# Modulated transformer layer: rotary attention and gated depthwise convolution branches

A Trainium2 kernel in Tile, and a series of changes to it. Each change is traced through the code, then its result is given.

The kernel normalises and modulates the tokens, projects them into query, key, value, gate and convolution streams, and runs attention for pairs of query tiles. Most fp32 matmul operands are split into a high and a low F32R part, and matmuls sum the partial products in PSUM. The scores of two query tiles lie in the five banks of `s5`. Per tile, `op_q` writes scores, `op_ma` and `op_mb` form the negated row maximum in `nm`, and `op_ex` takes the exponential with that column as bias. Tile tracks most dependencies and slots, but for `s5` the function `s_deps` replaces tracked edges between PE, DVE and ACT by the listed `needs`.

## The inputs

The reference program's inputs, by name, type and shape:

~~~text
x: float32 [1, 1024, 1024]
c: float32 [1, 1024]
ctx: float32 [1, 256, 1024]
c_ctx: float32 [1024]
w_mod: float32 [1, 1024, 3072]
b_mod: float32 [1, 3072]
norm_w: float32 [1, 1024]
w_in: float32 [1, 1024, 2816]
q_norm_w: float32 [1, 64]
k_norm_w: float32 [1, 64]
conv_w: float32 [1, 31, 512]
conv_b: float32 [1, 512]
conv_ln_w: float32 [1, 512]
conv_ln_b: float32 [1, 512]
w_pw: float32 [1, 512, 512]
b_pw: float32 [1, 512]
w_out: float32 [1, 1024, 1024]
~~~

## The kernel

This version passes the check below. Parts that the changes do not touch are left out, as marked.

~~~python
from contextlib import ExitStack
import numpy as np
import concourse.bass as bass
import concourse.tile as tile
from concourse import mybir
from concourse.masks import make_identity
F32 = mybir.dt.float32
F32R = mybir.dt.float32r
BF16 = mybir.dt.bfloat16
AF = mybir.ActivationFunctionType
ALU = mybir.AluOpType
AX = mybir.AxisListType
PSUM = bass.MemoryType.PSUM
DRAM = bass.MemoryType.DRAM
P = 128
D = 1024
S = 1024
CTX = 256
NK = 8
DH = 64
KEYS = S + CTX
NKT = KEYS // P
CW = 31
PAD = (CW - 1) // 2
EPS = 1e-6
Q0, K0, ZA0, A0, G0, ZC0 = 0, 512, 768, 1280, 1792, 2304
ORDER = {
    "qa00": 0.0, "qb00": 1.04, "ma00": 2.04, "mb00": 2.2, "ex00": 3.76, "qa01": 3.85, "qb01": 4.53,
    "ma01": 4.67, "qa10": 4.92, "mb01": 5.68, "ex01": 6.68, "ma10": 7.84, "qb10": 7.85, "tr00": 9.04,
    "hi00": 9.12, "mb10": 9.25, "qa11": 10.61, "tr01": 10.82, "lo00": 11.28, "ex10": 11.29,
    "ra01": 11.91, "ma11": 11.95, "qb11": 12.11, "mb11": 12.21, "tr02": 12.52, "ra02": 12.61, "tr03": 12.72,
    "ex11": 13.94, "tr04": 14.13, "hi01": 14.29, "ra03": 15.32, "hi02": 15.33, "rz0": 15.73,
    "lo01": 16.12, "hi04": 16.52, "tr10": 16.57, "lo04": 16.94, "hi10": 17.07, "lo10": 17.18, "tr11": 17.88,
    "tr12": 18.15, "lo02": 18.2, "ra11": 18.85, "ra12": 19.38, "hi11": 19.67, "tr13": 19.76, "pv00": 19.87,
    "hi12": 19.92, "pv01": 19.97, "gs0": 19.98, "tr14": 20.25, "hi03": 20.45, "ra13": 20.56, "lo03": 21.12,
    "hi14": 22.35, "lo14": 23.44, "pv02": 23.58, "pv03": 24.18, "lo11": 25.13, "pv04": 25.21, "ol0": 25.34,
    "lo12": 25.5, "ad0": 26.34, "hi13": 26.94, "pv10": 27.39, "pv11": 27.57, "lo13": 28.72, "rz1": 29.84,
    "pv12": 30.43, "pv13": 30.65, "gs1": 30.74, "pv14": 31.13, "ol1": 32.16, "gt": 32.99, "ad1": 33.15, "mu": 33.33,
    "mh": 35.48, "ml": 36.74,
}
PERIOD = 13.4
ORDER0 = "qa00"
QTAG = {1: "acc", 2: "t", 3: "acc"}
QP = (-2.0, -1.99), (3.9, 3.91), (7.09, 7.19)
QN = 1.32, 7.57, 8.5
QS = 6.0, 11.0, 13.45
QT = 4.0
TAP, AHEAD = 1.33, 3.0
NPT = 0, 5, 5, 5
MODE = "DRRRD"
TAIL = 15 * PERIOD
CLOSE = 14
LN = 21.19, 23.45, 23.51, 27.61, 30.37, 30.38
SILU = 24.23
FIN = [], [(0, 0)], [(0, 1)], [(0, 2), (0, 3), (0, 4)]
OA = 23.31, 25.5, 31.35
WP = 8
MODF = 3
TLO = ['dp', 'pp', 'pp', 'dd', 'dd', 'dd', 'pd', 'dd']
START = (
    "L0 X0 L1 Q0 C0 W0 X1 Q1 L2 D0 Q2 R2 R0 L3 L4 Q3 R3 S0 | R1 C1 P00 P10 U00 W1 Q5 D1 M00 Q6 Q7 Q4 U10 R5 R4 R6 "
    "P20 R7 C2 M10 T3 P01 P11 V D2 U01 M01 P21 U11 C3 L5 M11 T4 D3 U20 C4 T5 U21 M21 M20 D4 L6 P30 U30 M30 C5 S1 "
    "P31 D5 T6 U31 L7 M31 P40 P50 U40 P41 M40 U41 C6 T7 D6 U50 M41 C7 P60 P51 D7 U51 U60 M50 P61 U61 M60 M51 P70 "
    "U70 P71 M61 U71 M70 M71"
)
class Layer:
    def __init__(self, ctx, tc, a):
        self.tc, self.nc, self.a = tc, tc.nc, a
        pool = lambda name, **kw: ctx.enter_context(tc.tile_pool(name=name, **kw))
        self.cst = pool("cst", bufs=1)
        self.big = pool("big", bufs=34)
        self.e5 = pool("e5", bufs=4)
        self.wk = pool("wk", bufs=8)
        self.sm = pool("sm", bufs=6)
        self.dram = pool("dram", bufs=1, space=DRAM)
        self.conv_queue, self.tap_queue = [], []
        self.t_pe = self.t_dve = 0.0
    def b4(self, shape, name, dt=F32):
        return self.big.tile(shape, dt, tag="b", name=name)
    def w2(self, shape, name, dt=F32):
        return self.wk.tile(shape, dt, tag="w", name=name)
    def small(self, shape, name, tag, bufs=4):
        return self.sm.tile(shape, F32, tag=tag, name=name, bufs=bufs)
    def bank(self, tag, name, dt=F32):
        raise NotImplementedError
    def split(self, hi, lo, src, hi_on="act", lo_on="dve"):
        nc = self.nc
        if hi_on == "act":
            nc.scalar.activation(hi, src, AF.Copy)
        else:
            nc.vector.tensor_copy(out=hi, in_=src)
        eng = nc.gpsimd if lo_on[0] == "p" else nc.vector
        eng.tensor_sub(out=lo, in0=src, in1=hi.bitcast(F32))
    def rstd(self, out, ss, scale):
        nc = self.nc
        n = out.shape[1]
        nc.vector.tensor_scalar(out=out, in0=ss, scalar1=scale, scalar2=EPS, op0=ALU.mult, op1=ALU.add)
        nc.gpsimd.tensor_tensor(out=out, in0=out, in1=self.mhalf[:, 0:n], op=ALU.pow)
    def pace(self, pe, dve):
        self.t_pe += pe
        for _ in range(round(pe / 5)):
            if self.tap_queue:
                self.tap_queue.pop(0)[1]()
        while self.conv_queue and self.t_dve + TAP <= self.t_pe + AHEAD:
            self.conv_queue.pop(0)()
            self.t_dve += TAP
        self.t_dve = max(self.t_dve, self.t_pe) + dve
    def setup(self):
        nc, a, cst = self.nc, self.a, self.cst
        row = lambda ap, n: ap.rearrange("o (r f) -> (o r) f", f=P)[0:n]
        crow = self.w2([16, P], "crow")
        brow = self.w2([24, P], "brow")
        nc.sync.dma_start(out=crow[0:8], in_=row(a["c"], 8))
        nc.scalar.dma_start(out=crow[8:16], in_=a["c_ctx"].rearrange("(r f) -> r f", f=P))
        nc.scalar.dma_start(out=brow[0:16], in_=row(a["b_mod"], 16))
        nc.scalar.dma_start(out=brow[16:24], in_=row(a["norm_w"], 8))
        self.ident = ident = cst.tile([P, P], F32, name="ident")
        make_identity(nc, ident)
        self.identr = cst.tile([P, P], F32R, name="identr")
        nc.vector.tensor_copy(out=self.identr, in_=ident)
        self.mhalf = cst.tile([P, 16], F32, name="mhalf")
        nc.gpsimd.memset(self.mhalf, -0.5)
        self.ones = cst.tile([P, P], F32, name="ones")
        nc.gpsimd.memset(self.ones, 1.0)
        pc = self.bank("t", "pc")
        nc.tensor.transpose(out=pc[:, 0:16], in_=crow, identity=ident[0:16, 0:16])
        self.sc = sc = cst.tile([P, 16], F32, name="sc")
        nc.scalar.activation(sc, pc[:, 0:16], AF.Silu)
        self.chl = chl = cst.tile([P, NK, 4], F32R, name="chl")
        cv = chl.rearrange("p k (s w) -> p w s k", w=2)
        scv = sc.rearrange("p (s k) -> p s k", s=2)
        nc.vector.tensor_copy(out=cv[:, 0], in_=scv)
        nc.vector.tensor_sub(out=cv[:, 1], in0=scv, in1=cv[:, 0].bitcast(F32))
        pb = self.bank("t", "pb")
        nc.tensor.transpose(out=pb[:, 0:24], in_=brow, identity=ident[0:24, 0:24])
        self.bcol = bcol = cst.tile([P, 24], F32, name="bcol")
        nc.vector.tensor_copy(out=bcol[:, 0:8], in_=pb[:, 0:8])
        nc.vector.tensor_scalar(out=bcol[:, 8:16], in0=pb[:, 8:16], scalar1=1.0, scalar2=None, op0=ALU.add)
        nc.vector.tensor_copy(out=bcol[:, 16:24], in_=pb[:, 16:24])
        self.modc = cst.tile([P, NK, 4], F32, name="modc")
    def vectors(self):
        nc, a, cst = self.nc, self.a, self.cst
        row = lambda ap, n: ap.rearrange("o (r f) -> (o r) f", f=P)[0:n]
        vrow = self.w2([16, P], "vrow")
        cwrow = self.w2([CW, 512], "cwrow")
        for i, n in enumerate(("conv_b", "conv_ln_w", "conv_ln_b", "b_pw")):
            nc.sync.dma_start(out=vrow[4 * i:4 * i + 4], in_=row(a[n], 4))
        nc.sync.dma_start(out=cwrow, in_=a["conv_w"].rearrange("o w c -> (o w) c"))
        pw = self.bank("t", "pcw")
        for b in range(4):
            nc.tensor.transpose(out=pw[:, b * 32:b * 32 + CW], in_=cwrow[:, b * P:(b + 1) * P],
                                identity=self.ident[0:CW, 0:CW])
        nc.tensor.transpose(out=pw[:, 128:144], in_=vrow, identity=self.ident[0:16, 0:16])
        self.cw = cst.tile([P, 4, 32], F32, name="cw")
        nc.vector.tensor_copy(out=self.cw[:, :, 0:CW],
                              in_=pw[:, 0:128].rearrange("p (b w) -> p b w", w=32)[:, :, 0:CW])
        self.vcol = cst.tile([P, 16], F32, name="vcol")
        nc.vector.tensor_copy(out=self.vcol, in_=pw[:, 128:144])
    def tables(self):
        nc, a, cst = self.nc, self.a, self.cst
        wq = cst.tile([P, DH], F32, name="wq")
        self.wkn = wk = cst.tile([P, DH], F32, name="wkn")
        nc.sync.dma_start(out=wq, in_=a["q_norm_w"].partition_broadcast(P))
        nc.sync.dma_start(out=wk, in_=a["k_norm_w"].partition_broadcast(P))
        cs = self.b4([P, 2, 8, DH], "cs")
        nc.sync.dma_start(out=cs, in_=a["rope"].rearrange("s (t p) d -> p s t d", p=P))
        nc.vector.tensor_scalar(out=wq, in0=wq, scalar1=1.0 / 8.0, scalar2=None, op0=ALU.mult)
        self.tq = self.b4([P, 2, 8, DH], "tq")
        self.tk = self.b4([P, 2, 8, DH], "tk")
        for t, w in ((self.tk, wk), (self.tq, wq)):
            nc.gpsimd.tensor_mul(out=t.rearrange("p s t d -> p (s t) d"), in0=cs.rearrange("p s t d -> p (s t) d"),
                                 in1=w.unsqueeze(1).broadcast_to([P, 16, DH]))
    def w_stage(self, src, cols, name, h):
        st = self.b4([P, 4, 256], f"{name}s{h}")
        o = 0
        for c0, w in cols:
            self.nc.sync.dma_start(out=st[:, :, o:o + w],
                                   in_=src[h * 512:(h + 1) * 512, c0:c0 + w].rearrange("(k p) n -> p k n", p=P))
            o += w
        return st
    def w_split(self, st, name, shape=(P, 4, 256), **on):
        hi = self.b4(list(shape), f"{name}h", F32R)
        lo = self.b4(list(shape), f"{name}l", F32R)
        self.split(hi, lo, st, **on)
        return hi, lo
    def load_w(self, src, cols, name, **on):
        hl = []
        for h in range(2):
            st = self.w_stage(src, cols, name, h)
            hl.append(self.w_split(st, f"{name}{h}", **on))
        return [x[0] for x in hl], [x[1] for x in hl]
    def mod_load(self, j):
        nc = self.nc
        wm = self.a["w_mod"][0]
        cols = [(j * P, P), (D + j * P, P)]
        if j >= MODF:
            self.wms[j] = [self.w_stage(wm, cols, f"wm{j}", h) for h in range(2)]
            return
        self.wms[j] = []
        for h in range(2):
            st = self.e5.tile([P, 4, 256], F32, tag="e", name=f"wm{j}{h}")
            for i, (c0, w) in enumerate(cols):
                nc.sync.dma_start(out=st[:, :, i * P:(i + 1) * P],
                                  in_=wm[h * 512:(h + 1) * 512, c0:c0 + w].rearrange("(k p) n -> p k n", p=P))
            self.wms[j].append(st)
    def mod_split(self, j):
        hl = [self.w_split(st, f"wm{j}{h}", lo_on=TLO[j][h]) for h, st in enumerate(self.wms[j])]
        self.wms[j] = [x[0] for x in hl], [x[1] for x in hl]
    def mod_mm(self, j):
        nc = self.nc
        parts = j >= MODF
        n = 4 if parts else 2
        self.rows = rows = self.bank("m", f"mrow{j}")
        ws = self.wms.pop(j)
        scv = self.sc.rearrange("p (s k) -> p s k", s=2)
        for k in range(NK):
            for i, w in enumerate(ws if parts else (ws,)):
                nc.tensor.matmul(rows[0:n, 0:256], lhsT=self.chl[:, k, :] if parts else scv[:, :, k],
                                 rhs=w[k // 4][:, k % 4, :], start=k == 0 and i == 0,
                                 stop=k == NK - 1 and (i == 1 or not parts))
# ... lines 221 to 244 left out
        def load(k):
            ws.append(self.b4([P, D], f"wg{k}"))
            nc.sync.dma_start(out=ws[k], in_=a["w_mod"][0, k * P:(k + 1) * P, 2 * D:3 * D])
        def add(k):
            if k == 0:
                nc.vector.tensor_scalar(out=acc, in0=ws[k], scalar1=self.sc[:, 0:1], scalar2=None, op0=ALU.mult)
            else:
                nc.vector.scalar_tensor_tensor(out=acc, in0=ws[k], scalar=self.sc[:, k:k + 1], in1=acc, op0=ALU.mult,
                                               op1=ALU.add)
        def total():
            self.gb = self.b4([P, D], "gb")
            nc.sync.dma_start(out=self.gb, in_=a["b_mod"][:, 2 * D:3 * D].partition_broadcast(P))
            for h in range(2):
                ps = self.bank("t", f"gps{h}")
                sl = slice(h * 512, (h + 1) * 512)
                nc.tensor.matmul(ps, lhsT=self.ones, rhs=acc[:, sl], start=True, stop=True)
                nc.vector.tensor_add(out=self.gb[:, sl], in0=ps, in1=self.gb[:, sl])
        return [lambda k=k: (load(k), add(k)) for k in range(NK)] + [total]
    def load_tokens(self, src, n, name):
        xs = []
        for t in range(n):
            x = self.b4([P, D], f"{name}{t}")
            self.nc.sync.dma_start(out=x, in_=src[t * P:(t + 1) * P, :])
            xs.append(x)
        return xs
    def norm_stats(self, x):
        junk = self.wk.tile([P, D], BF16, tag="w", name="junk")
        ss = self.small([P, 1], "ss", "ss")
        self.nc.scalar.activation(junk, x, AF.Square, accum_out=ss)
        r = self.small([P, 1], "rs", "rs")
        self.rstd(r, ss, 1.0 / D)
        return r
    def norm_tokens(self, xs):
        for x in xs:
            r = self.norm_stats(x)
            self.nc.vector.tensor_scalar(out=x, in0=x, scalar1=r, scalar2=None, op0=ALU.mult)
        return xs
    def turn_x(self, j, h):
        self.tp[j, h] = tp = self.bank("t", f"xt{j}{h}")
        for i in range(4):
            self.nc.tensor.transpose(out=tp[:, i * P:(i + 1) * P], in_=self.xs[h * 4 + i][:, j * P:(j + 1) * P],
                                     identity=self.ident)
    def make_u(self, j, h):
        if h == 0:
            self.uh.append(self.b4([P, S], f"uh{j}", F32R))
            self.ul.append(self.b4([P, S], f"ul{j}", F32R))
        u = self.w2([P, 512], f"u{j}{h}")
        self.nc.scalar.activation(u, self.tp[j, h], AF.Identity, bias=self.modc[:, j, 0:1], scale=self.modc[:, j, 2:3])
        sl = slice(h * 512, (h + 1) * 512)
        self.split(self.uh[j][:, sl], self.ul[j][:, sl], u, hi_on="dve", lo_on=("dve", "pool")[h])
# ... lines 295 to 315 left out
    def mm_T(self, acc, w, c, k, first, last, halves=(0, 1)):
        nc = self.nc
        hs, ls = w
        wh, wl = hs[k // 4][:, k % 4, c:c + P], ls[k // 4][:, k % 4, c:c + P]
        steps = [(wh, self.uh), (wh, self.ul), (wl, self.uh)]
        for i, (ww, uu) in enumerate(steps):
            for h in halves:
                nc.tensor.matmul(acc[h], lhsT=ww, rhs=uu[k][:, h * 512:(h + 1) * 512],
                                 start=first and i == 0, stop=last and i == 2)
    def proj_T(self, w, c, name):
        acc = [self.bank("acc", f"{name}{h}") for h in range(2)]
        for k in range(NK):
            self.mm_T(acc, w, c, k, k == 0, k == NK - 1)
        return acc
    def proj_tok(self, w, g, name, ctx=False, tag="acc"):
        acc = self.bank(tag, name)
        for t in range(2):
            self.mm_tok(acc, w, g, t, ctx)
        return acc.rearrange("p (t n) -> p t n", t=2)
    def mm_tok(self, acc, w, g, t, ctx=False):
        hs, ls = w
        for k in range(NK):
            if ctx:
                uh, ul = (u[k // 4][:, k % 4, t * P:(t + 1) * P] for u in (self.ch, self.cl))
            else:
                sl = slice((2 * g + t) * P, (2 * g + t + 1) * P)
                uh, ul = self.uh[k][:, sl], self.ul[k][:, sl]
            wh, wl = hs[k // 4][:, k % 4, :], ls[k // 4][:, k % 4, :]
            for i, (x, y) in enumerate(((uh, wh), (uh, wl), (ul, wh))):
                self.nc.tensor.matmul(acc[:, t * 256:(t + 1) * 256], lhsT=x, rhs=y, start=k == 0 and i == 0,
                                      stop=k == NK - 1 and i == 2)
    def glu(self, b, pa, pg):
        nc = self.nc
        up = self.e5.tile([P, S + 2 * PAD], F32, tag="e", name=f"up{b}")
# ... lines 350 to 358 left out
        def tap2(w):
            if w == CW - npt:
                st["y2"] = self.b4([P, S], f"yz{b}")
            for o in (0, 512):
                y2 = st["y2"][:, o:o + 512]
                if w == CW - npt:
                    nc.scalar.activation(y2, up[:, w + o:w + o + 512], AF.Identity, scale=cw[:, w:w + 1], bias=bias)
                else:
                    t = self.w2([P, 512], f"ct{b}{w}{o}")
                    nc.scalar.activation(t, up[:, w + o:w + o + 512], AF.Copy, scale=cw[:, w:w + 1])
                    nc.gpsimd.tensor_add(out=y2, in0=y2, in1=t)
        def tap(w):
            if w == 0:
                while self.tap_queue and self.tap_queue[0][0] == b:
                    self.tap_queue.pop(0)[1]()
                st["y"] = self.py.tile([P, S], F32, tag="y", name=f"yp{b}") if b < 3 else self.b4([P, S], f"y{b}")
# ... lines 375 to 390 left out
    def silu_zc(self, b, acc):
        nc = self.nc
        z = self.b4([P, S], f"zc{b}")
        for h in range(2):
            nc.scalar.activation(z[:, h * 512:(h + 1) * 512], acc[h], AF.Silu)
        nc.sync.dma_start(out=self.zc_d[:, b, :], in_=z)
    def ln_stats(self, g, t):
        nc = self.nc
        if t == 0:
            self.ns[g] = self.e5.tile([P, 2, 512], F32, tag="e", name=f"n{g}")
# ... lines 401 to 407 left out
        nc.vector.bn_stats(out=st, in_=n)
        self.mv[g, t] = mv = self.small([P, 3], "bmv", "bmv")
        nc.vector.bn_aggr(out=mv[:, 0:2], in_=st)
        self.rstd(mv[:, 2:3], mv[:, 1:2], 1.0)
    def ln_norm(self, g):
        for t in range(2):
            n, mv = self.ns[g][:, t], self.mv[g, t]
            self.nc.vector.tensor_scalar(out=n, in0=n, scalar1=mv[:, 0:1], scalar2=mv[:, 2:3], op0=ALU.subtract,
                                         op1=ALU.mult)
    def ln_swish(self, g):
        nc = self.nc
        self.zcr[g] = self.b4([P, 4, 256], f"zcr{g}")
        nc.sync.dma_start(out=self.zcr[g], in_=self.zc_d[:, :, g * 256:(g + 1) * 256])
        sh = self.b4([P, 4, 256], f"sh{g}", F32R)
        sl = self.b4([P, 4, 256], f"sl{g}", F32R)
        for bb in range(2):
            tp = self.bank("t", f"nt{g}{bb}")
            s = self.w2([P, 2, 256], f"s{g}{bb}")
            for i in range(2):
                b = 2 * bb + i
                for t in range(2):
                    nc.tensor.transpose(out=tp[:, i * 256 + t * P:i * 256 + (t + 1) * P],
                                        in_=self.ns[g][:, t, b * P:(b + 1) * P], identity=self.ident)
                nc.scalar.activation(s[:, i], tp[:, i * 256:(i + 1) * 256], AF.Silu,
                                     bias=self.vcol[:, 8 + b:9 + b], scale=self.vcol[:, 4 + b:5 + b])
            self.split(sh[:, 2 * bb:2 * bb + 2], sl[:, 2 * bb:2 * bb + 2], s)
        self.s[g] = sh, sl
    def pointwise(self, g, wp):
# ... lines 436 to 439 left out
        for ob in range(2):
            acc = self.pw_bank(g, ob)
            m = self.w2([P, 2, 256], f"m{g}{ob}")
            hi_w, lo_w = wp[ob]
            for i in range(2):
                o = acc[:, i * 256:(i + 1) * 256]
                for kb in range(4):
                    wh, wl = hi_w[:, kb, i * P:(i + 1) * P], lo_w[:, kb, i * P:(i + 1) * P]
                    for q, (x, y) in enumerate(((wh, sh), (wh, sl), (wl, sh))):
                        nc.tensor.matmul(o, lhsT=x, rhs=y[:, kb, :], start=kb == 0 and q == 0,
                                         stop=kb == 3 and q == 2)
                b = 2 * ob + i
                nc.vector.scalar_tensor_tensor(out=m[:, i], in0=o, scalar=self.vcol[:, 12 + b:13 + b],
                                               in1=self.zcr[g][:, b], op0=ALU.add, op1=ALU.mult)
            self.split(hi[:, 2 * ob:2 * ob + 2], lo[:, 2 * ob:2 * ob + 2], m)
        self.mc[g] = hi, lo
    def norm_rope(self, ps, nh, g, table, name):
        nc = self.nc
        n = 2 * nh
        w = n * DH
        pv = ps.rearrange("p t (h d) -> p t h d", d=DH)
        sq = self.w2([P, 2, nh, DH], f"{name}sq")
        nc.scalar.activation(sq, pv, AF.Square)
        ss = self.small([P, 16], "qss", "qss")[:, 0:n]
        nc.vector.tensor_reduce(out=ss, in_=sq.rearrange("p t h d -> p (t h) d"), axis=AX.X, op=ALU.add)
        r = self.small([P, 16], "qr", "qr")[:, 0:n]
        self.rstd(r, ss, 1.0 / DH)
        out = self.w2([P, n, DH], f"{name}o")
        if table is None:
            for t in range(2):
                nc.vector.tensor_mul(out=out[:, t * nh:(t + 1) * nh], in0=pv[:, t],
                                     in1=self.wkn.unsqueeze(1).broadcast_to([P, nh, DH]))
        else:
            t1 = self.w2([P, 2, nh, DH], f"{name}t1")
            t2 = self.w2([P, 2, nh, DH], f"{name}t2")
            for i, t in enumerate((t1, t2)):
                nc.vector.tensor_mul(out=t, in0=pv, in1=table[:, i, 2 * g:2 * g + 2, :].unsqueeze(2)
                                     .broadcast_to([P, 2, nh, DH]))
            ov, v1, v2 = (x.rearrange(s, s=2, e=16) for x, s in (
                (out, "p h (x s e) -> p s (h x) e"), (t1, "p t h (x s e) -> p s (t h x) e"),
                (t2, "p t h (x s e) -> p s (t h x) e")))
            for s in range(2):
                nc.gpsimd.tensor_add(out=ov[:, s], in0=v1[:, s], in1=v2[:, 1 - s])
        nc.gpsimd.tensor_mul(out=out, in0=out, in1=r.unsqueeze(2).broadcast_to([P, n, DH]))
        return out
    def kv(self, g, ps, ctx=False):
        nc = self.nc
        kt0 = 2 * g
        vs = ps[:, :, 128:256].rearrange("p t (h d) -> p t h d", d=DH)
        vd = self.v[:, kt0:kt0 + 2]
        nc.scalar.activation(vd[:, :, :, 0, :], vs, AF.Copy)
        nc.vector.tensor_sub(out=vd[:, :, :, 1, :], in0=vs, in1=vd[:, :, :, 0, :].bitcast(F32))
        k = self.norm_rope(ps[:, :, 0:128], 2, g, None if ctx else self.tk, f"k{g}")
        kd = self.b4([P, 4, 2, 2, DH], f"kd{g}", F32R)
        kb = k.unsqueeze(2).broadcast_to([P, 4, 2, DH])
        nc.scalar.activation(kd[:, :, 0], kb, AF.Copy)
        nc.vector.tensor_sub(out=kd[:, :, 1], in0=kb, in1=kd[:, :, 0].bitcast(F32))
        for kvh in range(2):
            tp = self.bank("t", f"kt{g}{kvh}", F32R)
            for w in range(2):
                for t in range(2):
                    nc.tensor.transpose(out=tp[:, w * 256 + t * P:w * 256 + (t + 1) * P],
                                        in_=kd[:, 2 * t + kvh, w].rearrange("p s d -> p (s d)"),
                                        identity=self.identr)
            nc.scalar.activation(self.kT[kvh][:, :, kt0 * P:(kt0 + 2) * P],
                                 tp.bitcast(F32).rearrange("p (w n) -> p w n", w=2), AF.Copy)
    def q(self, c, g, ps):
        return self.norm_rope(ps, 4, g, self.tq, f"q{c}{g}")
    def q_split(self, c, g, x):
        hl = self.b4([P, 8, 2, DH], f"hl{c}{g}", F32R)
        self.split(hl[:, :, 0], hl[:, :, 1], x)
        return hl
    def q_turn(self, c, g, hl, hp):
        nc = self.nc
        if hp == 0:
            self.qT[c].append(self.b4([P, 4, 256], f"qT{c}{g}", F32R))
        tp = self.bank("t", f"qt{c}{g}{hp}", F32R)
        for i in range(2):
            for t in range(2):
                nc.tensor.transpose(out=tp[:, i * 256 + t * P:i * 256 + (t + 1) * P],
                                    in_=hl[:, 4 * t + 2 * hp + i].rearrange("p s d -> p (s d)"),
                                    identity=self.identr)
        nc.scalar.activation(self.qT[c][g][:, 2 * hp:2 * hp + 2], tp.bitcast(F32).rearrange("p (w n) -> p w n", w=2),
                             AF.Copy)
    def silu_za(self, c, gp, accs):
        nc = self.nc
        z = self.b4([P, 4, 256], f"za{c}{gp}")
        for i, acc in enumerate(accs):
            nc.scalar.activation(z[:, 2 * i:2 * i + 2], acc, AF.Silu)
        nc.sync.dma_start(out=self.za_d[:, 4 * gp:4 * gp + 4, c * 256:(c + 1) * 256], in_=z)
    def op_q(self, u, t, part):
        nc, st = self.nc, self.st[u]
        g, h = u
        qt, kT = self.qT[h // 4][g], self.kT[h // 4]
        s0 = t * KEYS
        own = ((0, 512), (512, 512)) if t == 0 else ((256, 512), (768, 512))
        shared = ((1024, 256),) if t == 0 else ((0, 256),)
        before = [self.s_use[t], self.s_use[1 - t]] if part else [self.s_use[t]]
        for k0, n in shared if part else own:
            for w in range(2):
                mm = nc.tensor.matmul(self.s5[:, s0 + k0:s0 + k0 + n], lhsT=qt[:, h % 4, t * P:(t + 1) * P],
                                      rhs=kT[:, w, k0:k0 + n], start=w == 0, stop=w == 1)
                self.s_deps("PE", mm, [x for x in before if x])
        st["q", t, part] = mm.ins
    def s_deps(self, eng, ins, needs):
        tc = self.tc
        for x in needs:
            tc.add_manual_dep(ins.ins, x.name, self.sync_dep, reason="banks of s5")
        for e in ("PE", "DVE", "ACT"):
            if e != eng:
                tc.declare_no_dep(ins.ins, group="s5" + e, keep=needs, reason="other banks of s5")
        tc.add_to_no_dep_group("s5" + eng, ins.ins)
    def op_ma(self, u, t):
        st = self.st[u]
        st["nm", t] = nm = self.small([P, 2], "nm", "nm")
        r = self.nc.vector.reduce_max(out=nm[:, 0:1], in_=self.s5[:, 1536 * t:1536 * t + 1024], axis=AX.X, negate=True)
        self.s_deps("DVE", r, [st["q", t, 0]])
    def op_mb(self, u, t):
        st = self.st[u]
        nm = st["nm", t]
        junk = self.sm.tile([P, 256], BF16, tag="mj", name="mj", bufs=2)
        r = self.nc.vector.tensor_scalar(out=junk, in0=self.s5[:, 1024 + 256 * t:1280 + 256 * t], scalar1=-1.0,
                                         scalar2=nm[:, 0:1], op0=ALU.mult, op1=ALU.min, accum_out=nm[:, 1:2])
        self.s_deps("DVE", r, [st["q", t, 1]])
        st["mb", t] = r.ins
    def op_ex(self, u, t):
        nc, st = self.nc, self.st[u]
        if "z" not in st:
            st["z"] = self.small([P, 2], "z", "z")
        st["e", t] = e = self.e5.tile([P, KEYS], F32, tag="e", name=f"e{u[0]}{u[1]}{t}")
        ex = nc.scalar.activation(e, self.s5[:, t * KEYS:(t + 1) * KEYS], AF.Exp, bias=st["nm", t][:, 1:2],
                                  accum_out=st["z"][:, t:t + 1])
        self.s_deps("ACT", ex, [st["q", t, 0], st["q", t, 1], st["mb", t]])
        self.s_use[t] = ex.ins
    def op_tr(self, u, k):
        nc, st = self.nc, self.st[u]
        st["T", k] = tp = self.bank("t", f"pt{u[0]}{u[1]}{k}")
        for i in range(2):
            for t in range(2):
                nc.tensor.transpose(out=tp[:, i * 256 + t * P:i * 256 + (t + 1) * P],
                                    in_=st["e", t][:, (2 * k + i) * P:(2 * k + i + 1) * P], identity=self.ident)
    def op_ra(self, u, k):
        if MODE[k] == "D":
            return
        st = self.st[u]
        st["p", k] = self.b4([P, 2, 512], f"p{u[0]}{u[1]}{k}", F32R)
        st["raw", k] = raw = self.w2([P, 512], f"raw{u[0]}{u[1]}{k}")
        self.nc.scalar.activation(raw, st["T", k], AF.Copy)
        st["T", k] = raw
    def op_hi(self, u, k):
        nc, st = self.nc, self.st[u]
        if MODE[k] == "D":
            st["p", k] = p = self.b4([P, 2, 512], f"p{u[0]}{u[1]}{k}", F32R)
            nc.scalar.activation(p[:, 0], st["T", k], AF.Copy)
        else:
            nc.vector.tensor_copy(out=st["p", k][:, 0], in_=st["T", k])
    def op_lo(self, u, k):
        nc, st = self.nc, self.st[u]
        eng = nc.vector if MODE[k] == "D" else nc.gpsimd
        p = st["p", k]
        eng.tensor_sub(out=p[:, 1], in0=st["T", k], in1=p[:, 0].bitcast(F32))
    def op_pv(self, u, k):
        nc, st = self.nc, self.st[u]
        if k == 0:
            st["pv"] = self.pv_bank(u)
        for i in range(2):
            kt = 2 * k + i
            for j in range(2):
                nc.tensor.matmul(st["pv"][:, 0:256], lhsT=self.v[:, kt, u[1] // 4].rearrange("p w d -> p (w d)"),
                                 rhs=st["p", k][:, j, i * 256:(i + 1) * 256], start=kt == 0 and j == 0,
                                 stop=kt == 9 and j == 1)
    def op_rz(self, u):
        st = self.st[u]
        st["rz"] = self.small([P, 2], "rz", "rz")
        self.nc.vector.reciprocal(out=st["rz"], in_=st["z"])
    def op_gs(self, u):
        nc, st = self.nc, self.st[u]
        g, h = u
        if h % 2 == 0:
            self.gs = self.w2([P, 2, P], f"gs{g}{h}")
        st["gs"] = self.gs
        c = (h % 2) * DH
        nc.gpsimd.tensor_mul(out=self.gs[:, :, c:c + DH], in0=self.zas[g][:, :, h * DH:(h + 1) * DH],
                             in1=st["rz"].unsqueeze(2).broadcast_to([P, 2, DH]))
    def op_ol(self, u):
        nc, st = self.nc, self.st[u]
        rows = slice((u[1] % 2) * DH, (u[1] % 2 + 1) * DH)
        st["ol"] = self.w2([P, 256], f"ol{u[0]}{u[1]}")
        nc.scalar.activation(st["ol"][rows], st["pv"][DH:P, 0:256], AF.Copy)
    def op_ad(self, u):
        nc, st = self.nc, self.st[u]
        rows = slice((u[1] % 2) * DH, (u[1] % 2 + 1) * DH)
        if u[1] % 2 == 0:
            self.mm = self.w2([P, 256], f"mm{u[0]}{u[1]}")
        st["mm"] = self.mm
        nc.vector.tensor_add(out=self.mm[rows], in0=st["pv"][0:DH, 0:256], in1=st["ol"][rows])
    def op_gt(self, u):
        nc, st = self.nc, self.st[u]
        st["gt"] = tp = self.bank("t", f"gt{u[0]}{u[1]}")
        for t in range(2):
            nc.tensor.transpose(out=tp[:, t * P:(t + 1) * P], in_=st["gs"][:, t], identity=self.ident)
    def op_mu(self, u):
        st = self.st[u]
        st["m"] = self.w2([P, 256], f"ma{u[0]}{u[1]}")
        self.nc.vector.tensor_mul(out=st["m"], in0=st["gt"][:, 0:256], in1=st["mm"])
    def op_mh(self, u):
        g, h = u
        if h == 1:
            self.ma.append((self.b4([P, 4, 256], f"mah{g}", F32R), self.b4([P, 4, 256], f"mal{g}", F32R)))
        self.nc.scalar.activation(self.ma[g][0][:, h // 2], self.st[u]["m"], AF.Copy)
    def op_ml(self, u):
        g, h = u
        self.nc.gpsimd.tensor_sub(out=self.ma[g][1][:, h // 2], in0=self.st[u]["m"],
                                  in1=self.ma[g][0][:, h // 2].bitcast(F32))
# ... lines 654 to 679 left out
    def out_w(self, n, i, **on):
        return self.w_split(self.out_stage(n, i), f"wo{n}{i}", [P, 2, 512], **on)
    def out_stage(self, n, i):
        st = self.b4([P, 2, 512], f"wo{n}{i}s")
        self.nc.sync.dma_start(out=st, in_=self.a["w_out"][0, i * 256:(i + 1) * 256, n * 512:(n + 1) * 512]
                               .rearrange("(k p) n -> p k n", p=P))
        return st
    def out_mm(self, n, t, w, half):
        if half == 0:
            self.oacc[n, t] = self.bank("acc", f"o{n}{t}")
        mh, ml = (self.mc if half else self.ma)[t // 2]
        o = self.oacc[n, t]
        sl = slice(t % 2 * P, (t % 2 + 1) * P)
        for k in range(4):
            h, l = mh[:, k, sl], ml[:, k, sl]
            wh, wl = (x[:, k % 2, :] for x in w[2 * half + k // 2])
            for i, (p, q) in enumerate(((h, wh), (h, wl), (l, wh))):
                self.nc.tensor.matmul(o, lhsT=p, rhs=q, start=half == k == i == 0,
                                      stop=half == 1 and k == 3 and i == 2)
# ... lines 699 to 710 left out
    def run(self):
# ... lines 712 to 716 left out
        self.zc_d = self.dram.tile([P, 4, S], F32, name="zc_d")
        self.za_d = self.dram.tile([P, 8, 512], F32, name="za_d")
        self.kT = [self.cst.tile([P, 2, KEYS], F32R, name=f"kT{i}") for i in range(2)]
        self.v = self.cst.tile([P, NKT, 2, 2, DH], F32R, name="v")
        psum = lambda name, bufs: tc.tile_pool(name=name, bufs=bufs, space=PSUM)
        with ExitStack() as ctx:
            pt = ctx.enter_context(psum("pt", 2))
            pools = {"t": pt}
            self.bank = lambda tag, name, dt=F32: pools[tag].tile([P, 512], dt, tag=tag, name=name)
# ... lines 726 to 731 left out
            with ExitStack() as att:
                ps = att.enter_context(psum("ps", 1))
                self.s5 = ps.tile([P, 2 * KEYS], F32, tag="s5", name="s5")
                self.pv_bank = lambda u: pv.tile([P, 512], F32, tag="acc", name=f"pv{u[0]}{u[1]}")
# ... lines 736 to 740 left out
                def proj(g, t):
                    if t == 0:
                        acc[g] = self.bank(QTAG[g], f"q1{g}")
                    self.mm_tok(acc[g], wq, g, t)
# ... lines 745 to 754 left out
                def stage(n):
                    if n[1] == "o":
                        st[n] = self.out_stage(0, src[n])
                    else:
                        st[n] = self.w_stage(w_pw, [(src[n], 256)], n, 0)
                    wt[n] = [self.b4(list(st[n].shape), f"{n}{x}", F32R) for x in "hl"]
                def split(n, h):
                    hi, lo, x = (x.rearrange("p a b -> p (a b)")[:, 512 * h:512 * h + 512] for x in (*wt[n], st[n]))
                    self.split(hi, lo, x, hi_on="dve")
# ... lines 764 to 768 left out
                def tail_pools():
                    att.close()
                    pools["acc"] = ctx.enter_context(psum("po", 4))
                    pw = ctx.enter_context(psum("pw", 1))
                    self.pw_bank = lambda g, ob: (pw, pv)[ob].tile([P, 512], F32, tag="acc", name=f"pw{g}{ob}")
                    nw.extend([wt["wo0"], wt["wo1"]])
# ... lines 775 to 779 left out
                for f, t in zip(steps, LN):
                    add(TAIL + t, f)
                add(TAIL + SILU, lambda: self.nc.scalar.activation(self.small([P, 1], "sj", "sj"), self.ones[:, 0:1],
                                                                   AF.Silu))
                for g, t in enumerate(OA):
                    add(TAIL + t, lambda g=g: self.out_mm(0, g, nw, 0))
                self.attention(hooks)
            ws, done = {0: nw, 1: []}, []
            def finish(n, t):
                done.append((n, t))
                if n or t >= len(OA):
                    self.out_mm(n, t, ws[n], 0)
                self.out_mm(n, t, ws[n], 1)
                self.out_store(n, t)
            nw.extend(self.out_w(0, i, lo_on="pool") for i in (2, 3))
            for g in range(4):
                for i in range(4 * g, 4 * g + 4):
# ... lines 797 to 801 left out
                if g:
                    ws[1].append(self.out_w(1, g - 1, lo_on="pool"))
            for n in range(2):
                for t in range(8):
                    if (n, t) not in done:
                        finish(n, t)
                        if len(ws[1]) < 4:
                            ws[1].append(self.out_w(1, 3, lo_on="pool"))
    GLU = staticmethod(lambda b: [(A0 + b * P, P), (G0 + b * P, P)])
    def start(self, w_in):
# ... lines 812 to 816 left out
        def tokens(h):
            self.xs[4 * h:4 * h + 4] = self.load_tokens(x[h * 512:(h + 1) * 512], 4, f"x{h}")
        def split(h):
            for part, t in zip(w, self.w_split(st[h], f"wglu0{h}")):
                part.append(t)
        def mm(j, h):
            self.mm_T(pg, w, P, j, j == 0, j == NK - 1, (h,))
            self.mm_T(pa, w, 0, j, j == 0, j == NK - 1, (h,))
        def scale(i):
            self.nc.vector.tensor_scalar(out=self.xs[i], in0=self.xs[i], scalar1=r.pop(i), scalar2=None, op0=ALU.mult)
        steps = {"L": self.mod_load, "X": tokens, "W": lambda h: st.update({h: self.w_stage(w_in, wcol, "wglu0", h)}),
                 "S": split, "T": self.mod_split, "C": self.mod_mm, "D": self.mod_cols,
                 "Q": lambda i: r.update({i: self.norm_stats(self.xs[i])}), "R": scale,
                 "P": self.turn_x, "V": self.vectors, "U": self.make_u, "M": mm}
        first, rest = START.split("|")
        with self.tc.manual_schedule():
            for step in first.split():
                steps[step[0]](*(int(i) for i in step[1:]))
        for step in rest.split():
            steps[step[0]](*(int(i) for i in step[1:]))
        return pa, pg
    def project(self, acc0, w_in):
        self.glu(0, *acc0)
        seq = [("glu", 1), ("kv", 0), ("glu", 2), ("zc", 0), ("glu", 3), ("zc", 1), ("za", 0), ("za", 1), ("q", 0),
               ("q", 1)]
        colsof = {"glu": self.GLU, "kv": lambda i: [(K0, 256)], "zc": lambda i: [(ZC0 + 256 * i, 256)],
                  "za": lambda i: [(ZA0 + 256 * i, 256)], "q": lambda i: [(Q0 + 256 * i, 256)]}
        load = lambda s: self.load_w(w_in, colsof[s[0]](s[1]), f"w{s[0]}{s[1]}", lo_on="pool")
        nw = load(seq[0])
        self.tables()
        hl = {}
        for i, (kind, b) in enumerate(seq):
            w, nw = nw, load(seq[i + 1]) if i + 1 < len(seq) else None
            if kind == "glu":
                pg = self.proj_T(w, P, f"g{b}")
# ... lines 852 to 876 left out
            elif kind == "q":
                for g in range(4 if b == 0 else 1):
                    acc = self.proj_tok(w, g, f"q{b}{g}", tag="t" if b else "acc")
                    self.pace(5.2, 2.5)
# ... lines 881 to 890 left out
def rope_const():
    t = np.arange(S)
    freqs = (np.float32(10000.0) ** (-np.arange(0, 32, 2, dtype=np.float32) / np.float32(32))).astype(np.float32)
    ar = (t // 64).astype(np.float32)[:, None] * freqs[None, :]
    ac = (t % 64).astype(np.float32)[:, None] * freqs[None, :]
    cos = np.concatenate([np.cos(ar), np.cos(ar), np.cos(ac), np.cos(ac)], axis=1)
    sin = np.concatenate([np.sin(ar), -np.sin(ar), np.sin(ac), -np.sin(ac)], axis=1)
    return np.ascontiguousarray(np.stack([cos, sin]).astype(np.float32))
_INS = ["x", "c", "ctx", "c_ctx", "w_mod", "b_mod", "norm_w", "w_in", "q_norm_w", "k_norm_w", "conv_w", "conv_b",
        "conv_ln_w", "conv_ln_b", "w_pw", "b_pw", "w_out"]
def build(tc, aps):
    with ExitStack() as ctx:
        Layer(ctx, tc, aps).run()
def kernel(**inputs):
# ... lines 905 to 910 left out
    for n, v in host.items():
        arrays[f"in_{n}"] = v
        aps[n] = nc.dram_tensor(f"in_{n}", v.shape, mybir.dt.from_np(v.dtype), kind="ExternalInput").ap()
    aps["out"] = nc.dram_tensor("out_0", (1, S, D), F32, kind="ExternalOutput").ap()
# ... lines 915 to 920 left out
~~~

## The check

Each version is built for the chip and then run in the instruction-level simulator with its race detector on. The run must end, and the outputs must be finite and agree with the reference within bounds. A version can fail by a data race (a PSUM bank conflict among them), a semaphore race, a deadlock, NaN or inf, wrong values, a read of memory that it has not written, or a refusal by the build. The simulator fills memory that was never written with NaN and refuses most reads of bytes that still belong to an earlier tile. Tile gives a tile its slot at its first write; tiles of one tag take their slots in the order in which the code first writes them, while other ready work may be reordered; a deadlock over slots is found when the kernel is built.

## Change 1, to the kernel above

~~~diff
--- before.py
+++ after.py
@@ -58,7 +58,7 @@
 MODF = 3
 TLO = ['dp', 'pp', 'pp', 'dd', 'dd', 'dd', 'pd', 'dd']
 START = (
-    "L0 X0 L1 Q0 C0 W0 X1 Q1 L2 D0 Q2 R2 R0 L3 L4 Q3 R3 S0 | R1 C1 P00 P10 U00 W1 Q5 D1 M00 Q6 Q7 Q4 U10 R5 R4 R6 "
+    "L0 X0 L1 Q0 C0 W0 X1 Q1 L2 Y D0 Q2 R2 R0 L3 L4 Q3 R3 S0 | R1 C1 P00 P10 U00 W1 Q5 D1 M00 Q6 Q7 Q4 U10 R5 R4 R6 "
     "P20 R7 C2 M10 T3 P01 P11 V D2 U01 M01 P21 U11 C3 L5 M11 T4 D3 U20 C4 T5 U21 M21 M20 D4 L6 P30 U30 M30 C5 S1 "
     "P31 D5 T6 U31 L7 M31 P40 P50 U40 P41 M40 U41 C6 T7 D6 U50 M41 C7 P60 P51 D7 U51 U60 M50 P61 U61 M60 M51 P70 "
     "U70 P71 M61 U71 M70 M71"
@@ -109,11 +109,13 @@
         nc, a, cst = self.nc, self.a, self.cst
         row = lambda ap, n: ap.rearrange("o (r f) -> (o r) f", f=P)[0:n]
         crow = self.w2([16, P], "crow")
-        brow = self.w2([24, P], "brow")
+        brow = self.w2([40, P], "brow")
         nc.sync.dma_start(out=crow[0:8], in_=row(a["c"], 8))
         nc.scalar.dma_start(out=crow[8:16], in_=a["c_ctx"].rearrange("(r f) -> r f", f=P))
         nc.scalar.dma_start(out=brow[0:16], in_=row(a["b_mod"], 16))
         nc.scalar.dma_start(out=brow[16:24], in_=row(a["norm_w"], 8))
+        for i, n in enumerate(("conv_b", "conv_ln_w", "conv_ln_b", "b_pw")):
+            nc.scalar.dma_start(out=brow[24 + 4 * i:28 + 4 * i], in_=row(a[n], 4))
         self.ident = ident = cst.tile([P, P], F32, name="ident")
         make_identity(nc, ident)
         self.identr = cst.tile([P, P], F32R, name="identr")
@@ -132,30 +134,26 @@
         nc.vector.tensor_copy(out=cv[:, 0], in_=scv)
         nc.vector.tensor_sub(out=cv[:, 1], in0=scv, in1=cv[:, 0].bitcast(F32))
         pb = self.bank("t", "pb")
-        nc.tensor.transpose(out=pb[:, 0:24], in_=brow, identity=ident[0:24, 0:24])
+        nc.tensor.transpose(out=pb[:, 0:40], in_=brow, identity=ident[0:40, 0:40])
         self.bcol = bcol = cst.tile([P, 24], F32, name="bcol")
         nc.vector.tensor_copy(out=bcol[:, 0:8], in_=pb[:, 0:8])
         nc.vector.tensor_scalar(out=bcol[:, 8:16], in0=pb[:, 8:16], scalar1=1.0, scalar2=None, op0=ALU.add)
         nc.vector.tensor_copy(out=bcol[:, 16:24], in_=pb[:, 16:24])
+        self.vcol = cst.tile([P, 16], F32, name="vcol")
+        nc.vector.tensor_copy(out=self.vcol, in_=pb[:, 24:40])
         self.modc = cst.tile([P, NK, 4], F32, name="modc")
-    def vectors(self):
-        nc, a, cst = self.nc, self.a, self.cst
-        row = lambda ap, n: ap.rearrange("o (r f) -> (o r) f", f=P)[0:n]
-        vrow = self.w2([16, P], "vrow")
-        cwrow = self.w2([CW, 512], "cwrow")
-        for i, n in enumerate(("conv_b", "conv_ln_w", "conv_ln_b", "b_pw")):
-            nc.sync.dma_start(out=vrow[4 * i:4 * i + 4], in_=row(a[n], 4))
-        nc.sync.dma_start(out=cwrow, in_=a["conv_w"].rearrange("o w c -> (o w) c"))
+    def tap_rows(self):
+        self.cwrow = self.w2([CW, 512], "cwrow")
+        self.nc.sync.dma_start(out=self.cwrow, in_=self.a["conv_w"].rearrange("o w c -> (o w) c"))
+    def taps(self):
+        nc = self.nc
         pw = self.bank("t", "pcw")
         for b in range(4):
-            nc.tensor.transpose(out=pw[:, b * 32:b * 32 + CW], in_=cwrow[:, b * P:(b + 1) * P],
+            nc.tensor.transpose(out=pw[:, b * 32:b * 32 + CW], in_=self.cwrow[:, b * P:(b + 1) * P],
                                 identity=self.ident[0:CW, 0:CW])
-        nc.tensor.transpose(out=pw[:, 128:144], in_=vrow, identity=self.ident[0:16, 0:16])
-        self.cw = cst.tile([P, 4, 32], F32, name="cw")
+        self.cw = self.cst.tile([P, 4, 32], F32, name="cw")
         nc.vector.tensor_copy(out=self.cw[:, :, 0:CW],
                               in_=pw[:, 0:128].rearrange("p (b w) -> p b w", w=32)[:, :, 0:CW])
-        self.vcol = cst.tile([P, 16], F32, name="vcol")
-        nc.vector.tensor_copy(out=self.vcol, in_=pw[:, 128:144])
     def tables(self):
         nc, a, cst = self.nc, self.a, self.cst
         wq = cst.tile([P, DH], F32, name="wq")
@@ -827,7 +825,7 @@
         steps = {"L": self.mod_load, "X": tokens, "W": lambda h: st.update({h: self.w_stage(w_in, wcol, "wglu0", h)}),
                  "S": split, "T": self.mod_split, "C": self.mod_mm, "D": self.mod_cols,
                  "Q": lambda i: r.update({i: self.norm_stats(self.xs[i])}), "R": scale,
-                 "P": self.turn_x, "V": self.vectors, "U": self.make_u, "M": mm}
+                 "P": self.turn_x, "Y": self.tap_rows, "V": self.taps, "U": self.make_u, "M": mm}
         first, rest = START.split("|")
         with self.tc.manual_schedule():
             for step in first.split():
~~~

The change loads the four vector parameters in `setup` as rows 24 to 40 of `brow`, takes `vcol` from `pb`, and splits `vectors` into an early `tap_rows` and a later `taps`. Two things are to be checked: whether the `w` slots suffice while `cwrow` is held from `tap_rows` to `taps`, and whether `vcol` gets the same sixteen columns in the same order.

The pool `wk` has `bufs=8`, and every `w2` tile and every `junk` of `norm_stats` carries tag "w". Between `Y` and `V` the string `START` has `Q2 Q3 Q5 Q6 Q7 Q4`, six `junk` tiles, `U00 U10`, two `u` tiles, and `D0 D1`, two `mrs` tiles of `mod_cols`. A `junk` is written by one Square and read by nothing; a `u` is done with after its `split`, an `mrs` after its transposes. None of them reads anything that `taps` makes, so they rotate through the seven slots that `cwrow` leaves. `cwrow` itself waits only for its DMA. The bank of `pcw` is asked for at the same `V`, and the `xt` tiles ahead of it are emptied by `make_u`, which never reads `cw`. No circle closes.

`brow` now has 40 rows: 0 to 16 from `b_mod`, 16 to 24 from `norm_w`, and `24 + 4 * i` to `28 + 4 * i` for four names, which ends at 40. Every row that the 40-row transpose reads is written. `pb[:, 24:40]` holds `conv_b`, `conv_ln_w`, `conv_ln_b`, `b_pw` at `vcol` columns 0, 4, 8, 12, as `vrow` did before; `ln_swish` and `pointwise` index from 4, 8 and 12.

Verdict: it passes the check.

Result: the version passed the check.

## Change 2, to the kernel above

~~~diff
--- before.py
+++ after.py
@@ -25,11 +25,11 @@
 EPS = 1e-6
 Q0, K0, ZA0, A0, G0, ZC0 = 0, 512, 768, 1280, 1792, 2304
 ORDER = {
-    "qa00": 0.0, "qb00": 1.04, "ma00": 2.04, "mb00": 2.2, "ex00": 3.76, "qa01": 3.85, "qb01": 4.53,
-    "ma01": 4.67, "qa10": 4.92, "mb01": 5.68, "ex01": 6.68, "ma10": 7.84, "qb10": 7.85, "tr00": 9.04,
-    "hi00": 9.12, "mb10": 9.25, "qa11": 10.61, "tr01": 10.82, "lo00": 11.28, "ex10": 11.29,
+    "qa00": 0.0, "qb00": 1.04, "ma00": 2.04, "mb00": 2.2, "mc00": 2.74, "ex00": 3.76, "qa01": 3.85, "qb01": 4.53,
+    "ma01": 4.67, "qa10": 4.92, "mb01": 5.68, "mc01": 5.74, "ex01": 6.68, "ma10": 7.84, "qb10": 7.85, "tr00": 9.04,
+    "hi00": 9.12, "mb10": 9.25, "mc10": 9.58, "qa11": 10.61, "tr01": 10.82, "lo00": 11.28, "ex10": 11.29,
     "ra01": 11.91, "ma11": 11.95, "qb11": 12.11, "mb11": 12.21, "tr02": 12.52, "ra02": 12.61, "tr03": 12.72,
-    "ex11": 13.94, "tr04": 14.13, "hi01": 14.29, "ra03": 15.32, "hi02": 15.33, "rz0": 15.73,
+    "mc11": 12.89, "ex11": 13.94, "tr04": 14.13, "hi01": 14.29, "ra03": 15.32, "hi02": 15.33, "rz0": 15.73,
     "lo01": 16.12, "hi04": 16.52, "tr10": 16.57, "lo04": 16.94, "hi10": 17.07, "lo10": 17.18, "tr11": 17.88,
     "tr12": 18.15, "lo02": 18.2, "ra11": 18.85, "ra12": 19.38, "hi11": 19.67, "tr13": 19.76, "pv00": 19.87,
     "hi12": 19.92, "pv01": 19.97, "gs0": 19.98, "tr14": 20.25, "hi03": 20.45, "ra13": 20.56, "lo03": 21.12,
@@ -551,25 +551,25 @@
         tc.add_to_no_dep_group("s5" + eng, ins.ins)
     def op_ma(self, u, t):
         st = self.st[u]
-        st["nm", t] = nm = self.small([P, 2], "nm", "nm")
+        st["nm", t] = nm = self.small([P, 3], "nm", "nm")
         r = self.nc.vector.reduce_max(out=nm[:, 0:1], in_=self.s5[:, 1536 * t:1536 * t + 1024], axis=AX.X, negate=True)
         self.s_deps("DVE", r, [st["q", t, 0]])
     def op_mb(self, u, t):
         st = self.st[u]
-        nm = st["nm", t]
-        junk = self.sm.tile([P, 256], BF16, tag="mj", name="mj", bufs=2)
-        r = self.nc.vector.tensor_scalar(out=junk, in0=self.s5[:, 1024 + 256 * t:1280 + 256 * t], scalar1=-1.0,
-                                         scalar2=nm[:, 0:1], op0=ALU.mult, op1=ALU.min, accum_out=nm[:, 1:2])
+        r = self.nc.vector.reduce_max(out=st["nm", t][:, 1:2], in_=self.s5[:, 1024 + 256 * t:1280 + 256 * t],
+                                      axis=AX.X, negate=True)
         self.s_deps("DVE", r, [st["q", t, 1]])
-        st["mb", t] = r.ins
+    def op_mc(self, u, t):
+        nm = self.st[u]["nm", t]
+        self.nc.vector.tensor_tensor(out=nm[:, 2:3], in0=nm[:, 0:1], in1=nm[:, 1:2], op=ALU.min)
     def op_ex(self, u, t):
         nc, st = self.nc, self.st[u]
         if "z" not in st:
             st["z"] = self.small([P, 2], "z", "z")
         st["e", t] = e = self.e5.tile([P, KEYS], F32, tag="e", name=f"e{u[0]}{u[1]}{t}")
-        ex = nc.scalar.activation(e, self.s5[:, t * KEYS:(t + 1) * KEYS], AF.Exp, bias=st["nm", t][:, 1:2],
+        ex = nc.scalar.activation(e, self.s5[:, t * KEYS:(t + 1) * KEYS], AF.Exp, bias=st["nm", t][:, 2:3],
                                   accum_out=st["z"][:, t:t + 1])
-        self.s_deps("ACT", ex, [st["q", t, 0], st["q", t, 1], st["mb", t]])
+        self.s_deps("ACT", ex, [st["q", t, 0], st["q", t, 1]])
         self.s_use[t] = ex.ins
     def op_tr(self, u, k):
         nc, st = self.nc, self.st[u]
~~~

The change makes `op_mb` a plain negated maximum, adds `op_mc` to combine both columns into `nm[:, 2:3]`, and drops `st["mb", t]` from the needs of `op_ex`. Two things are to be checked: whether `op_ex` is ordered after the `op_mc` write that its bias reads, and whether `op_q` overwrites the shared columns of `s5` only after `op_mb` has read them.

`op_ex` takes its bias from `nm[:, 2:3]`, which only `op_mc` writes. `s_deps` declares no dependency on members of `s5PE` and `s5DVE` outside `needs`, and an instruction enters such a group only through `s_deps`. `op_mc` never calls it, so Tile keeps the edge from its write to the bias read. It also keeps the edges from `op_ma` and `op_mb` to `op_mc`, which reads columns 0 and 1. In `ORDER` each `mc` key follows its `mb` and precedes its `ex`: 2.2, 2.74, 3.76 for the first and 12.21, 12.89, 13.94 for the last. The minimum of two negated maxima is the negated maximum of all 1280 scores.

`op_q` with `part` 1 waits on `s_use[t]` and `s_use[1 - t]`, both `op_ex` instructions. `op_mb` reads `1024 + 256 * t` to `1280 + 256 * t`, then comes `op_mc`, then `op_ex`, then the next `op_q`. That chain needs no direct edge from `op_mb`, so the shared columns are read before they are overwritten.

Verdict: it passes the check.

Result: the version passed the check.

## Change 3, to the kernel above

~~~diff
--- before.py
+++ after.py
@@ -569,7 +569,7 @@
         st["e", t] = e = self.e5.tile([P, KEYS], F32, tag="e", name=f"e{u[0]}{u[1]}{t}")
         ex = nc.scalar.activation(e, self.s5[:, t * KEYS:(t + 1) * KEYS], AF.Exp, bias=st["nm", t][:, 1:2],
                                   accum_out=st["z"][:, t:t + 1])
-        self.s_deps("ACT", ex, [st["q", t, 0], st["q", t, 1], st["mb", t]])
+        self.s_deps("ACT", ex, [st["q", t, 0], st["q", t, 1]])
         self.s_use[t] = ex.ins
     def op_tr(self, u, k):
         nc, st = self.nc, self.st[u]
~~~

The change removes `st["mb", t]` from the list of needs that `op_ex` passes to `s_deps`. Two things are to be checked: whether `op_ex` is ordered after the `op_mb` write of `nm[:, 1:2]` under `declare_no_dep` on group `s5DVE`, and whether `op_q`, waiting on `s_use`, overwrites the shared columns of `s5` only after `op_mb` has read them.

`nm[:, 1:2]` has one writer, the `accum_out` of `op_mb`. That instruction passes through `s_deps("DVE", ...)` and so joins group `s5DVE`. `op_ex` calls `declare_no_dep` on `s5DVE` with `keep=needs`, and the list now holds only `st["q", t, 0]` and `st["q", t, 1]`. The group names instructions, not buffers, so the edge through `nm` is dropped together with the edges through `s5`. Of its edges to these groups, `op_ex` keeps the last matmul of each part. `op_mb` needs that same `st["q", t, 1]`, and after it must still run through 256 columns before its accumulator is written. ACT may start on the matmul alone and read column 1 of a fresh `nm` tile in which only `op_ma` can have written, and that only column 0. The bias is memory that was never written.

`op_q` also drops `s5DVE` and waits on `s_use`, an `op_ex`. With `op_mb` gone from that chain, the next scores can overwrite columns that it has yet to read. This second fault comes later, since that `op_q` waits for the very `op_ex` whose bias read is already bad.

Verdict: it reads memory that it has not written, or goes out of bounds.

Result: the version read memory that it had not written, or went out of bounds.

~~~text
RuntimeError: Attempt to read data for sbuf tensor nm_2974 (id: 360) accessed memory that's uninitialized
~~~
